# A change to a kernel

A Trainium2 kernel in raw Bass. Each change is traced through the code before it is run; then its result is given, and at the end why.

## The inputs

From the reference program:

~~~python
D_MODEL = 2048
BATCH = 1
SEQ = 256
DEPTH = 1
CTX_LEN = 256
GRID_W = 64
CHUNK = 128
EPS = 1e-6
ADA_CHUNKS = 6
R_HEADS = 8
R_DK = 64
R_DV = 128
R_QK = R_HEADS * R_DK
R_WIDTH = R_HEADS * R_DV
ROPE_BASE = 10000.0
M_HEADS = 4
M_DK = 128
M_DV = 256
M_QK = M_HEADS * M_DK
M_WIDTH = M_HEADS * M_DV
M_CONV = 3
M_N_GATES = 2 * 2 * M_HEADS
P_HEADS = 8
P_NKEYS = 128
P_EXPERTS = P_NKEYS * P_NKEYS
P_DQ = 256
P_TOPK = 16
P_BLOCK = 128
IN_SPLITS = (R_QK, R_QK, R_WIDTH, R_WIDTH, M_QK, M_QK, M_WIDTH, M_WIDTH, M_N_GATES, D_MODEL, D_MODEL)
IN_COLS = 2 * R_QK + 2 * R_WIDTH + 2 * M_QK + 2 * M_WIDTH + M_N_GATES + 2 * D_MODEL
N_MEM = 256
NEG = -1e30
POOL_WINDOWS = (2, 4, 8, 16)
POOL_GROUPS = 4
POOL_GW = D_MODEL // 8
POOL_W = POOL_GROUPS * POOL_GW
SWA_CONFIGS = ((128, 1), (512, 4), (2048, 16))
SWA_GROUPS = 3
SWA_HPG = 4
SWA_HEADS = SWA_GROUPS * SWA_HPG
HEAD_DIM = 128
SWA_QKV = SWA_HEADS * HEAD_DIM
SWA_OUT = SWA_HPG * HEAD_DIM
BLK = 128
GLA_HEADS = 4
def setup_inputs(seed=0):
    out = dict(first_inputs(seed))
    for name, value in second_inputs(seed + 1).items():
        if name != "x":
            out[name + "_2"] = value
    return out
def setup_inputs(seed=0):
    import zlib
    import numpy as np
    out = dict(_drawn_inputs(seed))
    spreads = {}
    factors = {}
    for name, (base, spread) in spreads.items():
        noise = np.random.default_rng([zlib.crc32(name.encode()), seed]).standard_normal(out[name].shape)
        drawn = base * np.exp(spread * noise) if base else spread * noise
        out[name] = jnp.asarray(drawn.astype(out[name].dtype))
    for name, factor in factors.items():
        out[name] = (out[name] * factor).astype(out[name].dtype)
    return out
~~~

## The kernel

This version passes the check below. Parts that the changes do not touch are left out, as marked.

~~~python
from contextlib import ExitStack
import numpy as np
import concourse.bass as bass
from concourse import mybir
F32 = mybir.dt.float32
F32R = mybir.dt.float32r
U32 = mybir.dt.uint32
ALU = mybir.AluOpType
ACT = mybir.ActivationFunctionType
AX = mybir.AxisListType.X
ds = bass.ds
P = 128
T = 256
TB = T // P
D = 2048
KB = D // P
# ... lines 17 to 22 left out
RQ, RK, RV, RG, MQ, MK, MV, MO, MG = 0, 512, 1024, 2048, 3072, 3584, 4096, 5120, 6144
GR, GM = 6160, 8208
N_GATES = 16
# ... lines 26 to 140 left out
def phase_modulation(nc, e):
    ring, ps = e.ring, e.ps
    with ExitStack() as ctx:
# ... lines 144 to 165 left out
        def _(sp):
# ... lines 167 to 169 left out
            ring.load_turn(sp, turn_of(e.io["w_in"][0], slice(RK, RK + CG)), ADA1)
# ... lines 171 to 228 left out
            dve.wait_ge(ada_ready, 1)
        @block.tensor
        def _(pe):
            pe.sem_inc(e.split.free, e.split.free_after(0))
            pe.wait_ge(rows_in, 160)
            pe.wait_ge(silu_done, 1)
            pe.transpose(ps[:, 6, 0:92], rows_b[:], e.ident[0:92, 0:92]).then_inc(rows_turned, 1)
            pe.transpose(ps[:, 7, 0:P], rows_a[:], e.ident[:]).then_inc(rows_turned, 1)
            pe.wait_ge(cols_ready, 1)
            for i in range(TILES):
                k, half = divmod(i, HALVES)
                ring.arrived(pe, i % SLOTS, i // SLOTS)
                for j in range(QUARTERS):
                    at = slice(j * TILE_M, (j + 1) * TILE_M)
                    mm = pe.matmul(ps[at, half], cond_wide[:, k], ring.tile[:, i % SLOTS, j], start=(k == 0), stop=(k == KB - 1),
                                   tile_position=(0, j * TILE_M))
                mm.then_inc(ring.used, 1)
                f = i - X_FROM
                if 0 <= f < KB:
                    if f == 0:
                        pe.wait_ge(xn_ready, 4)
                    if f >= 2:
                        pe.wait_ge(x_out, f - 1)
                    for j in range(4):
                        tr = pe.transpose(ps[:, 4 + f % 2, j * P:(j + 1) * P], normed[j][:, f * P:(f + 1) * P], e.ident[:])
                    tr.then_inc(x_turned, 1)
            for half in range(HALVES):
                pe.wait_ge(rows_out, half + 1)
                for i in range(CG // P):
                    tr = pe.transpose(ps[:, 6 + half, i * P:(i + 1) * P], cond_rows[:, half, i * P:(i + 1) * P], e.ident[:])
                tr.then_inc(cond_turned, 1)
    ring.turn += ADA1
def phase_projection(nc, e):
    ring, ps, io = e.ring, e.ps, e.io
    with ExitStack() as ctx:
        sem = phase_semaphores(nc, ctx)
        sb = lambda name, shape, dt=F32: ctx.enter_context(nc.sbuf_tensor(name, shape, dt))
        tb_done, cols_out, gates_in, gates_done = sem("tb_done"), sem("cols_out"), sem("gates_in"), sem("gates_done")
        split = e.split
        cond_tile = sb("cond_ring", [P, 4, TILE_K // 2, CG])
        w_gate = e.lat[:, 0, 0:KB * N_GATES].rearrange("p (k n) -> p k n", n=N_GATES)
        w_gate_split = sb("w_gate_split", [P, KB, 2, N_GATES], F32R)
        w_gate_hi, w_gate_lo = w_gate_split[:, :, 0], w_gate_split[:, :, 1]
        w_in, base = io["w_in"][0], ring.turn
        CHUNKS = ((RK, 0), (RV, 512), (RV + CG, 1024), (MK, 1536), (MV, 2048), (MV + CG, 2560), (MQ, None), (RQ, None))
        CONTEXT, GATES_AT = 6, 3
        QUARTERS = (8, 10, 10, 10, 10, 10, 6, 0)
        N = len(CHUNKS)
        BIAS_AT = CONTEXT * SLOTS + 4
        TILES = N * SLOTS
        width = [TB if at is None else 2 * TB for _, at in CHUNKS]
        first_out = [sum(width[:c]) for c in range(N)]
        first_quarter = [sum(QUARTERS[:c]) for c in range(N)]
        OUT_BANKS, SUM_BANK = 5, 7
        out_bank = lambda q: ps[:, 2 + q % OUT_BANKS]
        ADA1, ADA2 = 2 * D // CG, 4 * D // CG
        assert sum(QUARTERS) == ADA2 * SLOTS
        COND_SLOTS, PIECES, ACCS = 4, 2, 4
        SUM_GROUPS, SUM_M = 4, 32
        PIECE_K = TILE_K // PIECES
        BY_SCALAR = 2
        def quarters_of(m):
            c, t = divmod(m, SLOTS)
            start, count = first_quarter[c], QUARTERS[c]
            return range(start + count * t // SLOTS, start + count * (t + 1) // SLOTS)
        def sums_after(m):
            per = SLOTS * SUM_GROUPS
            return range(quarters_of(m - 1).start // per if m else 0, quarters_of(m).start // per)
        cond_acc = (e.lat[:, 0, 11 * CG:12 * CG], e.lat[:, 1, 11 * CG:12 * CG], e.lat[:, 1, 0:CG], sb("cond_acc", [P, CG])[:])
        ROWS_EACH = ADA2 // SUM_GROUPS
        pick = sb("cond_pick", [P, ROWS_EACH + SUM_M])
        cond_bias, cond_rows = e.lat[:, 0, RG:RG + CG], e.lat[:, 1, RG:RG + CG]
        group_rows = lambda j: slice(SUM_M * j, SUM_M * j + ROWS_EACH)
        bias_zero = sem("cond_bias_zero")
        gate_rows, gates_out, gates_turned = e.lat[0:2 * N_GATES, 0, 0:2 * T], sem("gates_out"), sem("gates_turned")
        cond_landed = [sem(f"cond_landed{s}") for s in range(COND_SLOTS)]
        cond_bias_in, cond_used, cond_summed, cond_done = sem("cond_bias_in"), sem("cond_used"), sem("cond_summed"), sem("cond_done")
        cond_ready, cond_stored, h_out, ctx_out = sem("cond_rows_ready"), sem("cond_stored"), sem("h1_out"), sem("ctx_h1_out")
        x_summed, x_ready, ctx_ready = sem("h1_summed"), sem("h1_ready"), sem("ctx_h1_ready")
        pick_ready, pick_zero, gate_hi_ready, gate_lo_ready = sem("pick_ready"), sem("pick_zero"), sem("gate_hi_ready"), sem("gate_lo_ready")
# ... lines 309 to 315 stand in the diff
            for m in range(TILES):
                c, t = divmod(m, SLOTS)
                for q in quarters_of(m):
                    g, s = divmod(q, SLOTS)
                    rows = k_tile(io["w_ada"][0], s, slice((g + ADA1) * CG, (g + ADA1 + 1) * CG))
                    for piece in range(PIECES * q, PIECES * (q + 1)):
                        at, first = piece % COND_SLOTS, piece % PIECES * PIECE_K
                        if piece >= COND_SLOTS:
                            sp.wait_ge(cond_used, piece - COND_SLOTS + 1)
                        sp.dma_start(cond_tile[:, at], rows[:, first:first + PIECE_K]).then_inc(cond_landed[at], 16)
                if m == BIAS_AT:
                    sp.wait_ge(bias_zero, 1)
                    for j in range(SUM_GROUPS):
                        sp.dma_start(cond_bias[group_rows(j)], rows_of_group(io["b_ada"][0, 2 * D:6 * D], j)).then_inc(cond_bias_in, 16)
                first = CHUNKS[c + 1][0] if c + 1 < N else GR
                ring.load(sp, t, k_tile(w_in, t, slice(first, first + CG)), base + c + 1)
            sp.wait_ge(cond_ready, 1)
            for j in range(SUM_GROUPS):
                sp.dma_start(rows_of_group(e.mod_rows[0], j), cond_rows[group_rows(j)]).then_inc(cond_stored, 16)
# ... lines 335 to 342 stand in the diff
                else:
                    act.wait_ge(x_summed, k - BY_SCALAR + 1)
                act.activation(e.hT_hi[:, k], e.hT[:, k], ACT.Identity, scale=e.scale1[:, k, 0:1], bias=e.ada[:, k, 0:1]).then_inc(h_out, 1)
            def modulate_ctx(k):
                scale, shift = e.scale1[:, k, 1:2], e.ada[:, k, 1:2]
                act.activation(e.ch_sum[k], e.chT[:, k], ACT.Identity, scale=scale, bias=shift)
                act.activation(e.chT_hi[:, k], e.chT[:, k], ACT.Identity, scale=scale, bias=shift).then_inc(ctx_out, 1)
            def modulate(first):
                for k in range(first, first + TILE_K, 2):
                    for half in (modulate_x, modulate_ctx):
                        half(k)
                        half(k + 1)
            def columns(c):
                first, at_context = CHUNKS[c]
                if c == N - 1:
                    act.wait_ge(cond_done, ADA2 // SUM_GROUPS)
                    act.wait_ge(gates_kept, 1)
                if c == CONTEXT:
                    act.wait_ge(gates_done, 1)
                for j in range(width[c]):
                    if j < width[c] - 1:
                        act.wait_ge(tb_done, sum(width[:c]) - c + j + 1)
                    else:
                        act.wait_ge(split.free, split.free_after((c + 1) * SLOTS))
# ... lines 367 to 372 stand in the diff
                    modulate((m + 1) * TILE_K)
                if m % SLOTS == 0 and m:
                    columns(m // SLOTS - 1)
                if m == SLOTS:
                    act.wait_ge(gates_in, 16)
                    act.activation(w_gate_hi, w_gate, ACT.Copy).then_inc(gate_hi_ready, 1)
            columns(N - 1)
        @block.gpsimd
        def _(pool):
            for m in range(TILES + 1):
                split.write_lo(pool, ring, (m % SLOTS, base + m // SLOTS), m)
                if m == 0:
                    pool.memset(pick[:], 0.0).then_inc(pick_zero, 1)
                    pool.wait_ge(pick_zero, 1)
                    pool.memset(pick[:, ROWS_EACH:ROWS_EACH + 1], 1.0).then_inc(pick_ready, 1)
                if m == SLOTS:
                    pool.wait_ge(gate_hi_ready, 1)
                    pool.tensor_tensor(w_gate_lo, w_gate, w_gate_hi, ALU.subtract).then_inc(gate_lo_ready, 1)
                if m == BIAS_AT - 1:
                    pool.wait_ge(split.free, split.free_after(CONTEXT * SLOTS))
                    pool.memset(cond_bias, 0.0).then_inc(bias_zero, 1)
        @block.tensor
        def _(pe):
            def lhs(k, j):
                if j < TB:
                    return e.h_split(k, j)
                cols = slice((j - TB) * P, (j - TB + 1) * P)
                return e.chT_hi[:, k, cols], e.chT_lo[k][:, cols]
            def dense(m):
                c, t = divmod(m, SLOTS)
                for h in range(2):
                    at = split.place(t, h)
                    if h == 0:
                        pe.wait_ge(split.first_ready, m + 1)
                    else:
                        pe.wait_ge(ring.used, (base + c) * SLOTS + t + 1)
                    for j in range(width[c]):
                        q = first_out[c] + j
                        if c == 0 and j in (0, TB):
                            pe.wait_ge(x_ready if j == 0 else ctx_ready, t * TILE_K + (h + 1) * split.HALF)
                        if t == 0 and h == 0 and q >= OUT_BANKS:
                            pe.wait_ge(cols_out, q - OUT_BANKS + 1)
                        for kk in range(split.HALF):
                            k = t * TILE_K + h * split.HALF + kk
                            (hi, lo), w_hi, w_lo = lhs(k, j), split.hi[:, at, kk], split.lo[:, at, kk]
                            pe.matmul(out_bank(q), hi, w_hi, start=(k == 0), stop=False, skip_group_check=True)
                            pe.matmul(out_bank(q), hi, w_lo, start=False, stop=False, skip_group_check=True)
                            mm = pe.matmul(out_bank(q), lo, w_hi, start=False, stop=(k == KB - 1), skip_group_check=True)
                        if j == width[c] - 1:
                            mm.then_inc(split.free, 1)
                        elif t == SLOTS - 1 and h == 1:
                            mm.then_inc(tb_done, 1)
            def gate_columns():
                pe.wait_ge(gate_lo_ready, 1)
                for j, (hi, lo) in enumerate(((lambda k: e.hT_hi[:, k], lambda k: e.hT_lo[:, :, k]), (lambda k: e.chT_hi[:, k], lambda k: e.chT_lo[k]))):
                    for k in range(KB):
                        pe.matmul(ps[0:2 * N_GATES, 1, j * T:(j + 1) * T], w_gate_split[:, k].rearrange("p a n -> p (a n)"), hi(k),
                                  start=(k == 0), stop=(k == KB - 1), skip_group_check=True)
                        mm = pe.matmul(ps[0:N_GATES, 1, j * T:(j + 1) * T], w_gate_hi[:, k], lo(k), start=False, stop=(k == KB - 1), skip_group_check=True)
                mm.then_inc(gates_done, 1)
            def turn_gates():
                pe.wait_ge(gates_out, 1)
                for j in range(2 * TB):
                    tr = pe.transpose(ps[:, 1, j * 2 * N_GATES:(j + 1) * 2 * N_GATES], gate_rows[:, j * P:(j + 1) * P], e.ident[0:2 * N_GATES, 0:2 * N_GATES])
                tr.then_inc(gates_turned, 1)
            for m in range(TILES):
                dense(m)
                if m == 0:
                    pe.wait_ge(pick_ready, 1)
                if m == CONTEXT * SLOTS - 1:
                    gate_columns()
                if m == CONTEXT * SLOTS + 2:
                    turn_gates()
                for r in sums_after(m):
                    pe.wait_ge(cond_summed, (r + 1) * SUM_GROUPS)
                    for j in range(SUM_GROUPS):
                        mm = pe.matmul(ps[SUM_M * j:SUM_M * (j + 1), 0], pick[:, ROWS_EACH - r:ROWS_EACH - r + SUM_M], cond_acc[j],
                                       start=(r == 0), stop=(r == ROWS_EACH - 1), skip_group_check=True, tile_position=(0, SUM_M * j))
                    mm.then_inc(cond_done, 1)
        @block.vector
        def _(dve):
            step = e.dve_step
            def sum_x(k):
                dve.tensor_scalar(x_sum(k), blocks(e.hT[:, k]), e.scale1[:, k, 0:1], e.ada[:, k, 0:1], ALU.mult, ALU.add).then_inc(x_summed, 1)
            def low_x(k):
                dve.wait_ge(h_out, k + 1)
                dve.tensor_tensor(x_lo(k), x_sum(k), blocks(e.hT_hi[:, k]), ALU.subtract).then_inc(x_ready, 1)
            def low_ctx(k):
                dve.wait_ge(ctx_out, k + 1)
                dve.tensor_tensor(e.chT_lo[k], e.ch_sum[k], e.chT_hi[:, k], ALU.subtract).then_inc(ctx_ready, 1)
            def quarter(q):
                g, s = divmod(q, SLOTS)
                so_far = ps[:, SUM_BANK]
                for piece in range(PIECES * q, PIECES * (q + 1)):
                    at = piece % COND_SLOTS
                    dve.wait_ge(cond_landed[at], (piece // COND_SLOTS + 1) * 16)
                    for kk in range(PIECE_K):
                        k = s * TILE_K + piece % PIECES * PIECE_K + kk
                        if k == KB - 1 and g >= ACCS:
                            dve.wait_ge(cond_done, g // SUM_GROUPS)
                        if k == 0:
                            x = dve.tensor_scalar(so_far, cond_tile[:, at, kk], e.cT[:, k, 0:1], None, ALU.mult)
                        else:
                            x = dve.scalar_tensor_tensor(so_far if k < KB - 1 else cond_acc[g % ACCS], cond_tile[:, at, kk], e.cT[:, k, 0:1], so_far,
                                                         ALU.mult, ALU.add)
                        if kk < PIECE_K - 1:
                            step(x)
                    x.then_inc(cond_used, 1)
# ... lines 481 to 491 stand in the diff
                if k % TILE_K == TILE_K - 1:
                    quarter(k // TILE_K)
            for q in range(KB // TILE_K, ADA2 * SLOTS):
                if q == first_quarter[CONTEXT] + GATES_AT:
                    dve.wait_ge(gates_done, 1)
                    dve.tensor_copy(gate_rows, ps[0:2 * N_GATES, 1]).then_inc(gates_out, 1)
                quarter(q)
            dve.wait_ge(gates_turned, 1)
            dve.wait_ge(e.gate_bias_in, 16)
            both = ps[:, 1, 0:8 * N_GATES].rearrange("p (j a g) -> p j a g", j=4, a=2)
            step(dve.tensor_tensor(e.gates[:], both[:, :, 0], e.gate_bias[:].unsqueeze(1).to_broadcast([P, 4, N_GATES]), ALU.add))
            dve.tensor_tensor(e.gates[:], both[:, :, 1], e.gates[:], ALU.add).then_inc(gates_kept, 1)
            dve.wait_ge(cond_done, ADA2 // SUM_GROUPS)
            dve.wait_ge(cond_bias_in, 16 * SUM_GROUPS)
            dve.tensor_tensor(cond_rows, ps[:, 0], cond_bias, ALU.add).then_inc(cond_ready, 1)
    ring.turn += N
    e.split_tiles += N * SLOTS
def load_tiles(sp, ring, sources, turn, skip=0):
    for n, src in enumerate(sources):
        if n >= skip:
            ring.load(sp, n % SLOTS, src, turn + n // SLOTS)
def pieces_of(first, count, turn):
    return [(n % SLOTS, turn + n // SLOTS) for n in range(first, first + count)]
def used_after(tiles, turn):
    return turn * SLOTS + tiles
class WeightSplit:
    HALF = TILE_K // 2
    def __init__(self, nc, ctx, sem, name):
        self.hi, self.lo = (ctx.enter_context(nc.sbuf_tensor(f"{name}_{part}", [P, 4, self.HALF, CG], F32R)) for part in ("hi", "lo"))
        self.hi_ready, self.first_ready, self.free = sem(f"{name}_hi_ready"), sem(f"{name}_first_ready"), sem(f"{name}_free")
    def place(self, slot, h):
        return (2 * slot + h) % 4
    def free_after(self, tiles):
        return tiles * 2 + 4
    def write_hi(self, act, ring, piece, m):
        slot, turn = piece
        ring.arrived(act, slot, turn)
        for h in range(2):
            act.wait_ge(self.free, m * 2 + (h + 1))
            act.activation(self.hi[:, self.place(slot, h)], ring.tile[:, slot, h * self.HALF:(h + 1) * self.HALF], ACT.Copy).then_inc(self.hi_ready, 1)
    def write_lo(self, pool, ring, piece, m, halves=(0, 1)):
        slot, _ = piece
        for h in halves:
            at = self.place(slot, h)
            pool.wait_ge(self.hi_ready, m * 2 + (h + 1))
            pool.tensor_tensor(self.lo[:, at], ring.tile[:, slot, h * self.HALF:(h + 1) * self.HALF], self.hi[:, at],
                               ALU.subtract).then_inc(ring.used if h else self.first_ready, 1)
def gemm_split(pe, ring, split, pieces, m, lhs, banks, wait_free, tb_done):
    n = len(pieces) * TILE_K
    for t, (slot, turn) in enumerate(pieces):
        for h in range(2):
            at = split.place(slot, h)
            if h == 0:
                pe.wait_ge(split.first_ready, m + (t + 1))
            else:
                pe.wait_ge(ring.used, turn * SLOTS + (slot + 1))
            for tb, out in enumerate(banks):
                if t == 0 and h == 0:
                    wait_free(tb)
                for kk in range(split.HALF):
                    k = t * TILE_K + h * split.HALF + kk
                    (hi, lo), w_hi, w_lo = lhs(k, tb), split.hi[:, at, kk], split.lo[:, at, kk]
                    pe.matmul(out, hi, w_hi, start=(k == 0), stop=False)
                    pe.matmul(out, hi, w_lo, start=False, stop=False)
                    mm = pe.matmul(out, lo, w_hi, start=False, stop=(k == n - 1))
                if tb == len(banks) - 1:
                    mm.then_inc(split.free, 1)
                elif t == len(pieces) - 1 and h == 1:
                    mm.then_inc(tb_done, 1)
def bank_blocks(e, bank):
    return e.ps[:, bank].rearrange("p (a b t) -> p a b t", a=2, b=TB)
def log_sigmoid_on_vector(dve, step, sems, use, z, u, w, out):
    neg_abs, exp_done, one_plus, ln_done = sems
    dve.scalar_tensor_tensor(u, z, -1.0, z, ALU.mult, ALU.min).then_inc(neg_abs, 1)
    dve.wait_ge(exp_done, use)
    dve.tensor_scalar(w, u, 1.0, None, ALU.add).then_inc(one_plus, 1)
    dve.wait_ge(ln_done, use)
    step(dve.scalar_tensor_tensor(u, w, -1.0, u, ALU.add, ALU.subtract))
    step(dve.reciprocal(w, w))
    step(dve.tensor_tensor(u, u, w, ALU.mult))
# ... lines 572 to 579 left out
def phase_first_block(nc, e):
    ring, ps, io, lat, cxt = e.ring, e.ps, e.io, e.lat, e.cxt
    with ExitStack() as ctx:
# ... lines 583 to 588 left out
        base, w_in = ring.turn, io["w_in"][0]
# ... lines 590 to 626 left out
        J, R, H = 2 * TB, 2 * M_HEADS, M_HEADS
# ... lines 628 to 689 left out
        def sources(c):
            if c < Y0:
                return turn_of(w_in[:, COLS[c]:COLS[c] + CG], slice(0, CG))
# ... lines 693 to 699 left out
        def _(sp):
            sp.dma_start(rz, io["ret_decay"][0].rearrange("a h -> (a h)").partition_broadcast(P)).then_inc(tables, 16)
# ... lines 702 to 706 left out
            for c in range(1, N + 1):
# ... lines 708 to 712 left out
                if c == M_GATED // SLOTS + 2:
                    sp.wait_ge(y_ready, 1)
                    for n in range(N_OUT):
                        sp.dma_start(gt1(n), e.mod_rows[0, n * CG:(n + 1) * CG].partition_broadcast(P)).then_inc(late_in, 16)
                        sp.dma_start(x_again(n), tokens_of(io["x"][0])[:, :, n * CG:(n + 1) * CG]).then_inc(late_in, 16)
                if c == W0 + 1:
                    sp.wait_ge(m_turned, FILLS)
                    for n in range(N_OUT):
                        cols = slice(n * CG, (n + 1) * CG)
                        sp.dma_start(scale2(n), e.mod_rows[0, 2 * D:3 * D][cols].partition_broadcast(P)).then_inc(early_in, 16)
                        sp.dma_start(g2(n), io["norm2_g"][0, cols].partition_broadcast(P)).then_inc(early_in, 16)
                    for j in range(2):
                        sp.dma_start(early_keys(j), io["peer_keys"][0].rearrange("h a k d -> k (h a) d")[:, j * HP // 2:(j + 1) * HP // 2]).then_inc(early_in, 16)
                        sp.dma_start(early_shift(j), e.mod_rows[0, D + j * D // 2:D + (j + 1) * D // 2].partition_broadcast(P)).then_inc(early_in, 16)
# ... lines 727 to 731 left out
        def _(pe):
# ... lines 733 to 864 left out
            def numerator(n):
# ... lines 866 to 870 left out
                for tb in range(TB):
                    blocks = [j for j in range(J) if j >= TB or j == tb or (j > tb) == (d == 1)]
                    for i, j in enumerate(blocks):
                        begin, end = i == 0, i == len(blocks) - 1
# ... lines 875 to 1296 left out
def phase_peer(nc, e):
    ring, ps, io, TOP = e.ring, e.ps, e.io, PEER_TOP
    with ExitStack() as ctx:
# ... lines 1300 to 1379 left out
        def _(sp):
            sp.wait_ge(h2_ready, TB * H_FILLS)
            sp.dma_start(gt2_first, e.mod_rows[0, 3 * D:4 * D].partition_broadcast(P)).then_inc(gt2_first_in, 16)
# ... lines 1383 to 1392 left out
            sp.dma_start(g_pre, io["g_pre_2"][0].partition_broadcast(P)).then_inc(g_pre_in, 16)
            sp.wait_ge(lists_read, ROUTES)
            sp.dma_start(gt2, e.mod_rows[0, 3 * D:4 * D].partition_broadcast(P)).then_inc(tail_in, 16)
            sp.dma_start(final_g, io["final_g"].partition_broadcast(P)).then_inc(tail_in, 16)
# ... lines 1397 to 1681 left out
        def _(dve):
# ... lines 1683 to 1734 left out
            def copy_lo(tb, f):
# ... lines 1736 to 1739 left out
                dve.tensor_tensor(e.hT_lo[:, tb, 4 * f:4 * f + 4], ps[:, fill % 2].rearrange("p (a t) -> p a t", a=4),
# ... lines 1741 to 1823 left out
def phase_second_projection(nc, e):
    ring, ps, io, p2 = e.ring, e.ps, e.io, e.p2
    with ExitStack() as ctx:
        sem = phase_semaphores(nc, ctx)
        sb = lambda name, shape, dt=F32: ctx.enter_context(nc.sbuf_tensor(name, shape, dt))
        split, base, w_in = e.split2, ring.turn, io["w_in_2"][0]
# ... lines 1830 to 1891 left out
        def _(sp):
# ... lines 1893 to 1895 left out
            sp.dma_start(w_lr, w_in[:, C_LR:MEMQ].rearrange("(k p) n -> p k n", p=P)).then_inc(lr_in, 16)
# ... lines 1897 to 1899 left out
            sp.dma_start(gain, io["g_gla_2"][0].partition_broadcast(P)).then_inc(gla_in, 16)
            for c in range(1, N):
                load_tiles(sp, ring, turn_of(w_in[:, CHUNKS[c]:CHUNKS[c] + CG], slice(0, CG)), base + c)
# ... lines 1903 to 1906 left out
                if c == LSE_AT // SLOTS + 1:
# ... lines 1908 to 1910 left out
                    for a in range(2):
                        sp.dma_start(p2[:, a, SK:SK + 4 * W].rearrange("p (g d) -> p g d", d=W),
                                     io["w_pool_2"][0, 2 * a:2 * a + 2].rearrange("g (b c) d -> c (g b) d", c=P)).then_inc(pool_in, 16)
                        sp.dma_start(p2[:, a, SV + G * T:SV + G * T + 2 * W], io["pool_scale_2"][0, a * 2 * W:(a + 1) * 2 * W].partition_broadcast(P)).then_inc(pool_in, 16)
            load_tiles(sp, ring, turn_of(w_in, slice(G_LOGIT, G_LOGIT + CG)), base + N)
# ... lines 1916 to 1922 left out
        def _(pe):
# ... lines 1924 to 1976 left out
            def low_rank():
                pe.wait_ge(lr_lo_ready, 1)
                for k in range(KB):
                    hi, lo = e.hT_hi[:, k], e.hT_lo[:, :, k]
# ... lines 1981 to 2321 left out
def phase_second_merge(nc, e):
    ring, ps, io, p2 = e.ring, e.ps, e.io, e.p2
    with ExitStack() as ctx:
# ... lines 2325 to 2336 left out
        w_in = io["w_in_2"][0]
# ... lines 2338 to 2340 left out
        for q in range(Q):
            n, b = divmod(q, N_BRANCH)
            w, first, blocks = branches[b]
            cols = slice(n * CG, (n + 1) * CG)
            table += [(2 * q, t, KB // TILE_K, t * TILE_K) for t in range(KB // TILE_K)]
            table += [(2 * q + 1, t, blocks // TILE_K, first + t * TILE_K) for t in range(blocks // TILE_K)]
            sources += [k_tile(w_in[:, G_LOGIT + b * D:G_LOGIT + (b + 1) * D], t, cols) for t in range(KB // TILE_K)]
            sources += [k_tile(w, t, cols) for t in range(blocks // TILE_K)]
# ... lines 2349 to 2377 left out
        def lo_of(fill):
# ... lines 2379 to 2381 left out
            return e.hT_lo[:, :, 2 * f:2 * f + 2].rearrange("p b a t -> p a b t")
        block = ctx.enter_context(nc.Block())
        @block.sync
        def _(sp):
            def load_bias(n):
                for j in range(2):
                    sp.dma_start(bias_two(n, j).rearrange("p (b n) -> p b n", b=2),
                                 io["b_merge_2"][0][2 * j:2 * j + 2, n * CG:(n + 1) * CG].partition_broadcast(P)).then_inc(b_in[n % 2], 16)
            sp.wait_ge(last_gated, 1)
            load_bias(0)
            for m in range(SLOTS, ALL):
                ring.load(sp, m % SLOTS, sources[m], base + m // SLOTS)
                if m == 16:
                    sp.wait_ge(turned, FILLS_Y)
                    load_bias(1)
                    sp.dma_start(g_post, io["g_post_2"][0].rearrange("(a n) -> a n", a=2).partition_broadcast(P)).then_inc(post_in, 16)
# ... lines 2398 to 2572 left out
def build(nc, io, out):
    with ExitStack() as ctx:
# ... lines 2575 to 2578 left out
        e.io, e.out = io, out
        e.ps = ctx.enter_context(nc.psum_tensor("banks", [P, 8, CG], F32))
# ... lines 2581 to 2589 left out
        e.gates, e.gate_bias = sb("gates", [P, 2 * TB, N_GATES]), sb("gate_bias", [P, N_GATES])
        e.hT_hi, e.hT_lo = rounded("h_T_hi", [P, KB, T], hT_at), rounded("h_T_lo", [P, TB, KB, P], x_at)
        e.h_split = lambda k, tb: (e.hT_hi[:, k, tb * P:(tb + 1) * P], e.hT_lo[:, tb, k])
# ... lines 2593 to 2599 left out
        e.gate_bias_in = sem("gate_bias_in")
        pad_to_line(nc, ctx, "pad_stages")
        with ExitStack() as block1:
            sb1 = lambda name, shape: block1.enter_context(nc.sbuf_tensor(name, shape, F32))
            lat_at = next_place(nc)
            e.lat = sb1("lat_cols", [P, TB, MG])
            e.cxt = sb1("ctx_cols", [P, TB, 3072])
            e.lat_split = rounded("lat_split", [P, TB, MG], lat_at)
# ... lines 2608 to 2629 left out
INPUTS = ["x", "c", "ctx", "c_ctx", "w_ada", "b_ada", "norm1_g", "w_in", "ret_decay", "m_conv", "m_gate_bias", "w_ret_out",
# ... lines 2631 to 2639 left out
    io = {
        name: nc.dram_tensor(name, a.shape, mybir.dt.from_np(a.dtype), kind="ExternalInput").ap() for name, a in arrays.items()}
# ... lines 2642 to 2645 left out
~~~

## The check

Each version is built for the chip and then run in the instruction-level simulator with its race detector on. The run must end, and the outputs must be finite and agree with the reference within bounds. A version can fail by a data race, a semaphore race, a deadlock, NaN or inf, wrong values, a read of memory that it has not written, or a refusal by the build. The simulator fills memory that was never written with NaN and refuses most reads of bytes that still belong to an earlier tile. The race detector takes semaphore waits and drains, with what follows from them, as order. Queue order serves between TensorE's matmuls and transposes, except in the row-tile case below; on another engine it does not order a compute instruction's write after an earlier compute instruction's read, whatever the distance. It also counts as data races, when nothing orders them, two engines on one PSUM bank and 32-partition quadrant, reads included; two matmuls from different row tiles of one tiling mode into one bank and quadrant; and two Pool instructions in which different Q7 cores both read or both write the same 16 partitions, the cores being counted from each operand's start partition. A wait on an engine's compute instruction covers its earlier compute instructions. Most reads of SBUF or PSUM bytes last written under another tensor's name are refused, padding included.

## Change 1, to the kernel above

~~~diff
--- before.py
+++ after.py
@@ -309,7 +309,7 @@
         gates_kept = sem("gates_kept")
         rows_of_group = lambda ap, j: ap.rearrange("(r j n) -> j r n", n=CG, j=SUM_GROUPS)[j]
         blocks = lambda ap: ap.rearrange("p (b t) -> p b t", b=TB)
-        x_lo, x_sum = (lambda k: e.hT_lo[:, :, k]), (lambda k: e.x[:, :, k * P:(k + 1) * P])
+        x_lo, x_sum = (lambda k: e.hT_lo[:, :, k]), (lambda k: blocks(ps[:, 1, k * T:(k + 1) * T]) if k < BY_SCALAR else e.x[:, :, k * P:(k + 1) * P])
         block = ctx.enter_context(nc.Block())
         @block.sync
         def _(sp):
@@ -335,8 +335,6 @@
             sp.wait_ge(cond_stored, 16 * SUM_GROUPS)
         @block.scalar
         def _(act):
-            act.dma_start(e.gate_bias[:], io["m_gate_bias"][0].rearrange("a b c -> (a b c)").partition_broadcast(P)).then_inc(e.gate_bias_in, 16)
-            act.dma_start(w_gate, w_in[:, MG:MG + N_GATES].rearrange("(k p) n -> p k n", p=P)).then_inc(gates_in, 16)
             def modulate_x(k):
                 if k < BY_SCALAR:
                     act.activation(x_sum(k), blocks(e.hT[:, k]), ACT.Identity, scale=e.scale1[:, k, 0:1], bias=e.ada[:, k, 0:1])
@@ -367,6 +365,8 @@
                     dst = e.lat[:, j, first:first + CG] if j < TB else e.cxt[:, j - TB, at_context:at_context + CG]
                     act.activation(dst, out_bank(first_out[c] + j), ACT.Copy).then_inc(cols_out, 1)
             modulate(0)
+            act.dma_start(e.gate_bias[:], io["m_gate_bias"][0].rearrange("a b c -> (a b c)").partition_broadcast(P)).then_inc(e.gate_bias_in, 16)
+            act.dma_start(w_gate, w_in[:, MG:MG + N_GATES].rearrange("(k p) n -> p k n", p=P)).then_inc(gates_in, 16)
             for m in range(TILES):
                 split.write_hi(act, ring, ((m + 1) % SLOTS, base + (m + 1) // SLOTS), m + 1)
                 if m + 1 < SLOTS:
@@ -481,11 +481,10 @@
                     dve.wait_ge(cond_used, piece + 1)
                 if s == SLOTS - 1:
                     dve.sem_inc(cond_summed, 1)
-            sum_x(BY_SCALAR)
             for k in range(KB):
                 low_x(k)
                 if k % 2:
-                    for n in range(k + 2, min(k + 4, KB)):
+                    for n in range(k + 1, min(k + 3, KB)):
                         sum_x(n)
                     low_ctx(k - 1)
                     low_ctx(k)
~~~

### Trace

1. The diff, in order.
 - `x_sum(k)`: for k < BY_SCALAR (k = 0, 1) it becomes `blocks(ps[:, 1, k*T:(k+1)*T])`, PSUM bank 1, columns 0:256 and 256:512. For k ≥ 2 it stays in `e.x`.
 - The two `act.dma_start` lines (`e.gate_bias`, `w_gate`; semaphores `gate_bias_in`, `gates_in`) leave the head of the ScalarE stream.
 - The same two lines come back after `modulate(0)`.
 - VectorE: `sum_x(BY_SCALAR)` before the loop is removed, and the range `k + 2 .. k + 4` becomes `k + 1 .. k + 3` (semaphore `x_summed`).

2. Operands of the new `x_sum`. The writer is `act.activation(x_sum(k), blocks(e.hT[:, k]), ...)`, F32 into PSUM, which ScalarE may write with a 4-byte dtype. The reader is `dve.tensor_tensor(x_lo(k), x_sum(k), blocks(e.hT_hi[:, k]), ALU.subtract)`, with one PSUM input and one SBUF input. VectorE may take one tensor from PSUM. Shapes are [128, 2, 128] on all sides, and 2 × 256 fp32 fill exactly the 2 KiB bank. The operands are legal.

3. Is the value written before its read? ScalarE issues `x_sum(0)`, then `e.hT_hi[:, 0]` with `h_out` → 1. VectorE waits `h_out, k + 1` = 1. That wait covers the earlier ScalarE instruction too, so the data of k = 0 is in place; k = 1 likewise needs `h_out` = 2.

4. Bank 1 by bank, not by bytes: what may ScalarE do while VectorE reads it? `modulate(0)` with k = 0 calls `modulate_x(0)`, `modulate_x(1)`, `modulate_ctx(0)`, `modulate_ctx(1)`. The ScalarE stream is:
 - a: write bank 1, columns 0:256
 - b: write `hT_hi[:, 0]`, `h_out` = 1
 - c: write bank 1, columns 256:512
 - d: write `hT_hi[:, 1]`, `h_out` = 2
 The `k < BY_SCALAR` branch of `modulate_x` has no wait, so c follows b freely. VectorE begins its loop with `low_x(0)`, which waits only for `h_out` ≥ 1 and then reads bank 1, columns 0:256, on all 128 partitions. Nothing orders this read against c.

5. Could disjoint columns save it? The Trainium skill's PSUM page says that ScalarE and VectorE on one bank × quadrant collide even at disjoint columns, and that guarding must be by bank and quadrant. Both accesses cover all four quadrants of bank 1. Could another wait hold VectorE back? `low_x(0)` is its first loop instruction, and the removed `sum_x(2)` carried no wait. Could c be held until the read ends? `x_ready`, which the read increments, is awaited only by TensorE. The pair remains unordered.

6. `low_x(1)` waits for `h_out` ≥ 2, after c; for k ≥ 2 ScalarE writes no `x_sum`. So only the k = 0 read against the k = 1 write is exposed.

7. Other users of bank 1. The earlier phase's condition matmuls ran in another block, and its consumers there are left out. `gate_columns()` writes bank 1 at m = 23; `dense(0)` on the same engine has waited for `x_ready` 2 by then, hence for both reads. `SUM_BANK` is 7, the output banks are 2 to 6, the pick bank is 0.

8. Does the later `sum_x` starve anyone? After `low_x(1)` come n = 2, 3; at k = 3, 4 and 5; at k = 13, 14 and 15; at k = 15 none. All of 2..15 are made once. `modulate_x(2)` waits `x_summed` ≥ 1, met after `low_x(1)`, which needs only `h_out` 2. `modulate_x(4)` needs 3, met after `low_x(3)`, with `h_out` 4 given in `modulate(0)`. `modulate_x(8)` needs 7, given after `low_x(7)`. `write_hi(2)` wants `split.free` 6: 4 plus the two halves of `dense(0)`, which need k < 4 only. No cycle appears.

9. Moved DMAs. `gates_in` is awaited at m == SLOTS and `gate_bias_in` near the end on VectorE; both still follow the issue. `w_gate` lies in `e.lat[:, 0, 0:256]`, while `columns(0)` writes from column 512. The first ScalarE copy into `MQ` or `RQ` comes after `gates_done`. The move closes.

10. Weighing: one fault, on the first trip of the phase. The VectorE read of bank 1 for k = 0 and the ScalarE write of bank 1 for k = 1 have no order on any schedule, so the race detector is expected to report a PSUM bank conflict. No deadlock or build refusal stands before it.

Verdict before the run: it fails with a data race (chance of passing: 4 in 100).

### Result

The version failed with a data race.

~~~text
PsumBankConflict: PSUM bank conflict (core 0): DVE READ(banks) and the earlier Activation WRITE(banks) both use PSUM bank 1, partitions 0-31, and nothing orders them: the earlier instruction is Activation instruction #55 and engine DVE is only synchronized with Activation instructions through #54.
Prior Instruction I-921 : ACT Activation out=[dt.float32@banks_set+768:[[4096, 128], [1, 256]]] in=[dt.float32@h_T_set+256:[[4096, 128], [1, 256]], dt.float32@modulation_cols_set+2:[[64, 128], [1, 1]], dt.float32@modulation_scale_set+2:[[32, 128], [1, 1]], 0] func=ActivationFunctionType.Identity 
Current Instruction I-2890 : DVE TensorTensor wait:S[h1_out]>=1 out=[dt.float32r@h_T_lo_50_set:[[4096, 128], [2048, 2], [1, 128]]] in=[dt.float32@banks_set+512:[[4096, 128], [1, 256]], dt.float32r@h_T_hi_49_set:[[4096, 128], [1, 256]]] op=AluOpType.subtract  update:S[h1_ready]++1
~~~

## Trying a fix

Steps 4 and 5 found this fault. In the message, DVE I-2890 is `low_x(0)` reading `banks` from 512, waiting for `h1_out` ≥ 1; Activation I-921, instruction #55, writes `banks` from 768, which is `x_sum(1)`. DVE knows Activation only through #54. The read must follow both bank 1 writes.

~~~diff
--- before.py
+++ after.py
@@ -456,5 +456,5 @@
                 dve.tensor_scalar(x_sum(k), blocks(e.hT[:, k]), e.scale1[:, k, 0:1], e.ada[:, k, 0:1], ALU.mult, ALU.add).then_inc(x_summed, 1)
             def low_x(k):
-                dve.wait_ge(h_out, k + 1)
+                dve.wait_ge(h_out, max(k + 1, BY_SCALAR))
                 dve.tensor_tensor(x_lo(k), x_sum(k), blocks(e.hT_hi[:, k]), ALU.subtract).then_inc(x_ready, 1)
             def low_ctx(k):
~~~

For k = 0 the wait becomes `h_out` ≥ 2, which covers both ScalarE writes into bank 1. For k ≥ 1 nothing changes. `modulate_x(0)` and `modulate_x(1)` wait for nothing from VectorE, so no cycle arises, and `sum_x(2)` still follows `low_x(1)`. TensorE reaches bank 1 only after `x_ready` has covered both reads. The remaining risk is a second fault in the moved DMAs or in left-out lines, which looks small. Chance of passing: 92 in 100.

The patched version passed the check.

The run confirms that waiting for `h_out` ≥ 2 before `low_x(0)` cures the race in the simulator; the patched version was not run on a chip. It gives up the overlap of that read with ScalarE's two k = 1 instructions. "The read must follow both bank 1 writes" is too strict: the two sums could instead lie in different banks, a change to the `x_sum` line, or the k = 1 write could be held until `x_ready` ≥ 1, after the read. The hold until `x_ready` ≥ 1 was not run. The moved DMAs were not tested alone.

## Why change 1 failed

The rule that decides is the check's own and the Trainium skill's on PSUM: two engines may not use one bank and 32-partition quadrant unordered, even at disjoint columns. Before the change both sums lay in SBUF, in `e.x`, where the rule does not apply and separate columns were enough.

A chip would be exposed too. The skill gives overlapping ScalarE and VectorE accesses to one bank and quadrant as `PSUM_COLLISION`, status 1004, with colliding reads mostly wrong; a write that collides only with a read landed intact. Whether these two instructions overlap in time on a chip was not run.

The trace in hindsight. The forecast of a data race was right, and by the true cause; steps 4 and 5 decided it. Recounting `m = 23`, `split.free` 6 and the `x_summed` values 1, 3 and 7 confirms them. The patched version keeps the moved DMAs and the later `sum_x`, which settles the doubts in steps 8 and 9 for the simulator. Step 7 left the earlier phase's readers of bank 1 open because those lines are left out; the patched version still writes both sums there and passes.

To carry over. When intermediates that two engines share move into PSUM, compare every unordered pair of accesses from different engines, reads included, by bank and quadrant rather than by columns, including the writer's next iteration against the reader's current one.
